# A change to a kernel

A Trainium2 kernel in Tile. Each change is traced through the code before it is run; then its result is given, and at the end why.

## The inputs

From the reference program:

~~~python
D_MODEL = 1024
BATCH = 1
SEQ = 512
DEPTH = 2
N_A_LAYERS = DEPTH // 2
N_B_LAYERS = DEPTH - N_A_LAYERS
GDN_HEADS = 8
GDN_DK = 128
GDN_DV = 128
GDN_QK_WIDTH = GDN_HEADS * GDN_DK
GDN_V_WIDTH = GDN_HEADS * GDN_DV
GDN_CONV = 4
GDN_CHUNK = 64
GDN_IN_WIDTH = 2 * GDN_QK_WIDTH + 2 * GDN_V_WIDTH + 2 * GDN_HEADS
FOX_HEADS = 16
FOX_HD = 64
FOX_WIDTH = FOX_HEADS * FOX_HD
FOX_QBLOCK = 128
KV_WIDTH = 2 * FOX_WIDTH + FOX_HEADS
D_FF = int(math.ceil(8 * D_MODEL / 3 / 256) * 256)
RMS_EPS = 1e-6
kernel_name = "yoco_gdn_fox_hybrid"
_drawn_inputs = setup_inputs
def setup_inputs(seed: int = 0) -> dict:
    key = jax.random.key(seed)
    ks = jax.random.split(key, 20)
    f32 = jnp.float32
    def w(k, shape, fan_in):
        return jax.random.normal(k, shape, f32) * (fan_in ** -0.5)
    def gain(k, shape):
        return 1.0 + 0.1 * jax.random.normal(k, shape, f32)
    x = jax.random.normal(ks[0], (BATCH, SEQ, D_MODEL), f32)
    a_init = jax.random.uniform(ks[9], (N_A_LAYERS, GDN_HEADS), f32, 1.0, 16.0)
    dt = jnp.exp(jax.random.uniform(ks[10], (N_A_LAYERS, GDN_HEADS), f32, math.log(1e-3), math.log(0.1)))
    return {
        "x": x,
        "pre_mix_norm": gain(ks[1], (DEPTH, D_MODEL)),
        "post_mix_norm": gain(ks[2], (DEPTH, D_MODEL)),
        "pre_ffn_norm": gain(ks[3], (DEPTH, D_MODEL)),
        "post_ffn_norm": gain(ks[4], (DEPTH, D_MODEL)),
        "w_ffn_in": w(ks[5], (DEPTH, D_MODEL, 2 * D_FF), D_MODEL),
        "w_ffn_out": w(ks[6], (DEPTH, D_FF, D_MODEL), D_FF),
        "gdn_w_in": w(ks[7], (N_A_LAYERS, D_MODEL, GDN_IN_WIDTH), D_MODEL),
        "gdn_conv": w(ks[8], (N_A_LAYERS, GDN_CONV, 2 * GDN_QK_WIDTH + GDN_V_WIDTH), GDN_CONV),
        "gdn_a_log": jnp.log(a_init),
        "gdn_dt_bias": dt + jnp.log(-jnp.expm1(-dt)),
        "gdn_out_norm": gain(ks[11], (N_A_LAYERS, GDN_DV)),
        "gdn_w_out": w(ks[12], (N_A_LAYERS, GDN_V_WIDTH, D_MODEL), GDN_V_WIDTH),
        "kv_norm": gain(ks[13], (D_MODEL,)),
        "w_kv": w(ks[14], (D_MODEL, KV_WIDTH), D_MODEL),
        "b_forget": 2.0 + 0.5 * jax.random.normal(ks[15], (FOX_HEADS,), f32),
        "fox_w_q": w(ks[16], (N_B_LAYERS, D_MODEL, FOX_WIDTH), D_MODEL),
        "fox_w_o": w(ks[17], (N_B_LAYERS, FOX_WIDTH, D_MODEL), FOX_WIDTH),
    }
def setup_inputs(seed=0):
    import zlib
    import numpy as np
    out = dict(_drawn_inputs(seed))
    spreads = {}
    factors = {}
    for name, (base, spread) in spreads.items():
        noise = np.random.default_rng([zlib.crc32(name.encode()), seed]).standard_normal(out[name].shape)
        drawn = base * np.exp(spread * noise) if base else spread * noise
        out[name] = __import__('jax').numpy.asarray(drawn.astype(out[name].dtype))
    for name, factor in factors.items():
        out[name] = (out[name] * factor).astype(out[name].dtype)
    return out
~~~

## The kernel

This version passes the check below. Parts that the changes do not touch are left out, as marked.

~~~python
from contextlib import ExitStack
import numpy as np
import concourse.bass as bass
import concourse.tile as tile
from concourse import mybir
from concourse._compat import with_exitstack
from concourse.tensor_handle import DRamTensorHandle, PSumTensorHandle, SBTensorHandle
F32 = mybir.dt.float32
F32R = mybir.dt.float32r
BF16 = mybir.dt.bfloat16
AF = mybir.ActivationFunctionType
ALU = mybir.AluOpType
AX = mybir.AxisListType
P = 128
T = 512
D = 1024
KT = D // P
NC = T // P
GH = 8
FH = 16
DFF = 2816
FT = DFF // P
EPS = 1e-6
NEG = -1e30
ORDERED = {mybir.EngineType.PE, mybir.EngineType.DVE, mybir.EngineType.Activation, mybir.EngineType.Pool,
           mybir.EngineType.SP}
SLACK = 0.1
NEVER = 1e9
class Tile:
    def __init__(self, tag, index, pool, shape, dt, name, kw):
        self.tag, self.index, self.name, self.tile = tag, index, name, None
        self.before, self.last, self.cells, self.uses, self.first = None, None, {}, [], None
        space = str(pool.space)
        handle = PSumTensorHandle if bass.MemoryType.PSUM in space else DRamTensorHandle if bass.MemoryType.DRAM in space else SBTensorHandle
        self.proto = handle(name, shape, dt).ap()
        self.make = lambda: pool.tile(shape, dt, name=name, **kw)
    def real(self):
        if self.tile is None:
            self.tile = self.make()
        return self.tile
class View:
    def __init__(self, tensor, steps, proto):
        self.tensor, self.steps, self.proto = tensor, steps, proto
    def __getattr__(self, name):
        if name in ("rearrange", "bitcast", "unsqueeze", "broadcast_to"):
            return lambda *a, **k: View(self.tensor, (*self.steps, (name, a, k)), getattr(self.proto, name)(*a, **k))
        return getattr(self.proto, name)
    def __getitem__(self, key):
        return View(self.tensor, (*self.steps, ("__getitem__", (key,), {})), self.proto[key])
    def real(self):
        v = self.tensor.real()
        for name, a, k in self.steps:
            v = getattr(v, name)(*a, **k)
        return v
    def cells(self):
        (row, n), *dims = self.proto.ap
        key = (self.proto.offset, self.proto.ap, self.proto.dtype)
        if key not in CELLS:
            b = 2 if self.proto.dtype == BF16 else 4
            at = np.zeros(1, int) + self.proto.offset % row
            for step, count in dims:
                at = (at[:, None] + step * np.arange(count)[None]).reshape(-1)
            cols = np.unique(at * b // 128)
            p0 = self.proto.offset // row
            CELLS[key] = [(q, int(c)) for q in range(p0 // 32, (p0 + n - 1) // 32 + 1) for c in cols]
        return CELLS[key]
CELLS = {}
class Item:
    def __init__(self, eng, call, op, args, kw, plan):
        self.eng, self.call, self.op, self.args, self.kw = eng, call, op, args, kw
        self.on = "SP" if op == "dma_start" else eng
        self.busy, self.late, self.shares, self.outs, self.ins, self.grid = plan.noted
        self.step = plan.step
    def issue(self):
        real = lambda v: v.real() if isinstance(v, View) else v
        self.call(*[real(v) for v in self.args], **{k: real(v) for k, v in self.kw.items()})
class Group:
    def __init__(self, index, item):
        self.index, self.on, self.items, self.busy = index, item.on, [item], item.busy
        self.late, self.shares, self.grid = item.late, item.shares, item.grid
        self.before, self.after = {}, {}
def change(old, new):
    if None in (old, new) or old == new:
        return 0.0
    return 0.09 if new[0] and not old[0] else 0.05 if old[1:] != new[1:] else 0.0
class Plan:
    def __init__(self):
        self.free = dict.fromkeys(("PE", "DVE", "ACT", "POOL", "SP"), 0.0)
        self.written, self.read = {}, {}
        self.base, self.tags, self.bufs, self.held = {}, {}, {}, set()
        self.shared, self.finish, self.grid = [], 0.0, None
        self.items, self.step = [], 0
    def now(self):
        return self.free["PE"]
    def idle_until(self, t):
        self.free["PE"] = max(self.free["PE"], t)
    def engine(self, eng, name):
        plan = self
        class Planned:
            def __getattr__(self, op):
                def emit(*args, **kw):
                    plan.note(name, op, args, kw)
                    plan.items.append(Item(name, getattr(eng, op), op, args, kw, plan))
                return emit
        return Planned()
    def tile(self, tag, bufs, pool, shape, dt, name):
        names = self.tags.setdefault(tag or name, [])
        self.bufs[tag or name] = bufs
        assert len(names) < bufs or names[-bufs].name not in self.held, (tag, names[-bufs].name)
        at = 0.0
# ... lines 111 to 121 left out
    def parts(ap):
        row, *dims = ap.ap
        lo = ap.offset % row[0] if row[0] else ap.offset
        hi = lo + sum(max(0, step) * (n - 1) for step, n in dims)
        return range(lo // P, hi // P + 1)
    def hold(self, t, on=True):
        (self.held.add if on else self.held.discard)(t.tensor.name)
    def drop(self, t):
        self.read[t.tensor.name] = {0: 0.0}
    def slot(self, tag):
        names = self.tags.get(tag, [])
        bufs = self.bufs.get(tag, 0)
        if len(names) < bufs or not bufs:
            return 0.0
        old = names[-bufs].name
        if not self.read.get(old) or old in self.held:
            return NEVER
        return max(v for d in (self.written, self.read) for v in d.get(old, {}).values())
    def ready(self, *aps):
        t = 0.0
        for ap in aps:
            name = ap.tensor.name
            d = self.written.get(name, {})
            t = max([t, self.base.get(name, 0.0)] + [d.get(i, 0.0) for i in self.parts(ap)])
        return t
# ... lines 147 to 150 left out
        psum = any(bass.MemoryType.PSUM in str(a.space) for a in ins)
# ... lines 152 to 244 left out
        same = g and it.on == "PE" == g.on and it.step == g.items[-1].step and it.grid == g.grid
# ... lines 246 to 252 left out
        def after(other, lat):
            if other is not g:
                follow[other] = max(follow.get(other, -1.0), lat)
# ... lines 256 to 314 left out
        at, e = best
# ... lines 316 to 341 left out
def ordered(items):
# ... lines 343 to 355 left out
    SCH=(groups,start)
    return sorted(groups, key=lambda g: (start[g], g.index)), start
ROUNDS = 4
STAY = 0.0
LOG = []
# ... lines 361 to 381 left out
):
    nc = tc.nc
    plan = Plan()
    PE, DVE, ACT, POOL, SP = (
# ... lines 386 to 388 left out
    def pool(name, bufs=1, **kw):
        return ctx.enter_context(tc.tile_pool(name=name, bufs=bufs, **kw))
# ... lines 391 to 395 left out
    kpool = pool("work")
    spool = pool("small")
    psum = pool("psum", space=bass.MemoryType.PSUM)
    dram = pool("dram", space=bass.MemoryType.DRAM)
    counter = [0]
    def nm(s):
        counter[0] += 1
        return f"{s}_{counter[0]}"
    def t2(tag, bufs, dt=F32, p=None):
        return plan.tile(tag, bufs, (p or kpool), [P, T], dt, nm(tag))
    def a_tile():
        return t2("a", 8, p=apool)
    def w_tile():
        return t2("w", 8)
    def h_pair(dt=F32R):
        return plan.tile("h", 8, hpool, [P, 2, T], dt, nm("h"))
    def b_pair(dt=F32R):
        return plan.tile("b", 23, bpool, [P, 2, T], dt, nm("b"))
    def small(shape, tag, bufs, dt=F32):
        return plan.tile(tag, bufs, spool, shape, dt, nm(tag))
    def bank(tag, bufs):
        return plan.tile(tag, bufs, psum, [P, T], F32, nm(tag))
    def prj():
        return bank("prj", 3)
    def mid():
        return bank("mid", 2)
    def sm():
        return bank("sm", 2)
    def obank():
        return bank("ob", 1)
    def f(ap):
        return ap.bitcast(F32)
    def ck(c, n=P):
        return slice(c * n, (c + 1) * n)
    cst_sb = plan.tile(None, 1, const, [P, 2, P], F32, "cst_sb")
# ... lines 431 to 433 left out
    gains_sb = plan.tile(None, 1, const, [P, gains.shape[1]], F32, "gains_sb")
    heads_sb = plan.tile(None, 1, const, [P, 32], F32, "heads_sb")
    conv_sb = plan.tile(None, 1, const, [P, 24, 4], F32, "conv_sb")
    def gain(i, kt):
        return gains_sb[:, i * KT + kt : i * KT + kt + 1]
    PRE_MIX, POST_MIX, PRE_FFN, POST_FFN, KVN = 0, 2, 4, 6, 8
    onorm = gains_sb[:, 9 * KT : 9 * KT + 1]
    identb = plan.tile(None, 1, const, [P, P], BF16, "identb")
    negb = plan.tile(None, 1, const, [P, P], BF16, "negb")
    negq = plan.tile(None, 1, const, [P, P], BF16, "negq")
    SLR = plan.tile(None, 1, const, [P, P], F32R, "SLR")
    ones = plan.tile(None, 1, const, [P, P], F32, "ones")
    mhalf = plan.tile(None, 1, const, [P, NC], F32, "mhalf")
    phalf = plan.tile(None, 1, const, [P, NC], F32, "phalf")
    junk0 = plan.tile(None, 1, const, [P, 1], F32, "junk0")
# ... lines 449 to 451 left out
    def signal(name, after=0.0):
        signals[name] = max(plan.now(), current[0][5], plan.finish)
    def spawn(gen, prio=0.0):
        tasks.append([prio, len(tasks), plan.now(), gen, (), 0.0])
# ... lines 456 to 470 left out
        live = tasks
# ... lines 472 to 501 left out
    def land(pieces=1):
        i = len(landed)
        src, n, _, cols, _, _ = seq[i]
        t = plan.tile("wf", 4, wpool, [P, KT, P], F32, nm("wf"))
        landed.append(t)
        step = n // pieces
        return [lambda k=k: SP.dma_start(out=t[:, k : k + step, :cols], in_=src[:, k : k + step])
                for k in range(0, n, step)]
    def halve(pieces=1, act=ACT, dve=None):
# ... lines 511 to 515 left out
        else:
            hi = plan.tile("wh", 4, wpool, [P, KT, P], F32R, nm("wh"))
# ... lines 518 to 520 left out
        elif not thin:
            lo = plan.tile("wl", 4, wpool, [P, KT, P], F32R, nm("wl"))
# ... lines 523 to 530 left out
        def piece(k):
            a, h, l = (w[:, k : k + step, :cols] for w in (t, hi, lo))
            act.activation(h, a, AF.Copy)
            (dve or eng).tensor_tensor(out=l, in0=a, in1=f(h), op=ALU.subtract)
# ... lines 535 to 537 left out
    def landing():
        while len(landed) < min(used[0] + 5 + AHEAD, len(ready) + 4, len(seq)):
            for go in land():
                go()
    def next_halves():
        i = len(ready)
        landing()
        late = plan.free["DVE"] - plan.now()
        slow = late > 4.0 and used[0] < i and "n0.rs0" in signals
        for go in halve(dve=POOL if slow else DVE):
            go()
        landing()
        signal(f"half{i}")
    def halver():
        while len(ready) < len(seq):
            i = len(ready)
            if seq[i][5]:
                yield ("#b",)
            elif len(ring) > 3:
                yield (f"left{ring[-4]}",)
            yield (lambda: 0.0 if used[0] >= i else min(plan.free["DVE"], plan.free["POOL"]) - 0.4,)
            if len(ready) == i:
                next_halves()
    def calm(x=0.3):
        return lambda: plan.free["DVE"] - x
    def unit():
        i = used[0]
        used[0] += 1
        while len(ready) <= i:
            next_halves()
        landing()
        return ready[i]
    def spent(hi, n):
        i = index[hi.tensor.name]
        left[i] -= n
        if not left[i]:
            signals[f"left{i}"] = plan.now()
    MM = 0.216
    def product(ps, w, k, xp, first, last, tok=slice(0, T)):
        hi, lo = w
        PE.matmul(ps, lhsT=hi[:, k], rhs=xp[:, 0, tok], start=first, stop=False)
        PE.matmul(ps, lhsT=lo[:, k], rhs=xp[:, 0, tok], start=False, stop=False)
        PE.matmul(ps, lhsT=hi[:, k], rhs=xp[:, 1, tok], start=False, stop=last)
        spent(hi, tok.stop - tok.start)
    def thin_product(ps, w, k, xp):
        for i in range(2):
            PE.matmul(ps[0:32], lhsT=w[:, k], rhs=xp[:, i], start=k == 0 and i == 0, stop=k == KT - 1 and i == 1)
        spent(w, T)
    def products(ps, w, h, n=KT, first=True, last=True, tok=slice(0, T)):
        for k in range(n):
            yield (max(plan.base[ps.tensor.name], plan.ready(w[0][:, k], w[1][:, k], h[k][:, 0, tok], h[k][:, 1, tok])),)
            product(ps, w, k, h[k], first and k == 0, last and k == n - 1, tok)
    def split(pair, src):
        ACT.activation(pair[:, 0], src, AF.Copy)
        DVE.tensor_tensor(out=pair[:, 1], in0=src, in1=f(pair[:, 0]), op=ALU.subtract)
    HALF = (slice(0, T // 2), slice(T // 2, T))
    def accumulate(acc, src, k, tok, act=ACT, dve=DVE):
        sq = w_tile() if k else acc
        act.activation(sq[:, tok], src, AF.Square)
        if k:
            dve.tensor_tensor(out=acc[:, tok], in0=acc[:, tok], in1=sq[:, tok], op=ALU.add)
    def token_sums(ps, src, chunks):
        for c in chunks:
            PE.matmul(ps[:, c : c + 1], lhsT=src[:, ck(c)], rhs=ones[:, 0:1], start=True, stop=True)
    def token_rsqrt(acc, tok, r, use):
# ... lines 603 to 606 left out
        token_sums(ps, acc, cs)
        m = small([P, NC], "tokr", 4)
        DVE.tensor_scalar(out=m[:, sl], in0=ps[:, sl], scalar1=1.0 / D, scalar2=EPS, op0=ALU.mult, op1=ALU.add)
        POOL.tensor_tensor(out=r[:, sl], in0=m[:, sl], in1=mhalf[:, sl], op=ALU.pow)
# ... lines 611 to 615 left out
    def halves_of(x, k, sets, hs, tok, act=ACT, dve=DVE):
        for (g, _), h in zip(sets, hs):
            hi, lo, src = h[k][:, 0, tok], h[k][:, 1, tok], x[k][:, tok]
            act.activation(hi, src, AF.Copy, scale=gain(g, k))
            dve.scalar_tensor_tensor(out=lo, in0=src, scalar=gain(g, k), in1=f(hi), op0=ALU.mult, op1=ALU.subtract)
    class Norm:
        def __init__(self, name, sets):
            self.name, self.sets = name, sets
            self.h = [[alloc() for _ in range(KT)] for _, alloc in sets]
            self.acc, self.rs, self.r = w_tile(), w_tile(), small([P, NC], "tokn", 2)
        def factor(self, i, tok):
            def use(ps):
                ACT.activation(self.rs[:, tok], ps, AF.Copy)
            yield from token_rsqrt(self.acc, tok, self.r, use)
            signal(f"{self.name}.rs{i}")
    def boundary(i, x, mix, acc, g, norm):
        tok = HALF[i]
        r = small([P, NC], "tokp", 2)
        banks = []
        yield from token_rsqrt(acc, tok, r, banks.append)
# ... lines 636 to 649 left out
    def statistics(i, x, norm):
        tok = HALF[i]
        yield (calm(),)
        for k in range(KT):
            accumulate(norm.acc, x[k][:, tok], k, tok)
            yield (calm(),)
        yield from norm.factor(i, tok)
        if len(norm.sets) > 1:
            for k in range(KT):
                yield (calm(),)
                halves_of(x, k, norm.sets[1:], norm.h[1:], tok)
            signal(f"{norm.name}.g{i}")
    def mix_tiles():
        pairs = [b_pair(F32) for _ in range(KT // 2)]
        return [pairs[o // 2][:, o % 2] for o in range(KT)]
    def parts(n):
        return [range(k, min(k + KT, n)) for k in range(0, n, KT)]
# ... lines 667 to 671 left out
        def evac(o, ps, tok):
            if added:
                DVE.tensor_tensor(out=mix[o][:, tok], in0=ps[:, tok], in1=mix[o][:, tok], op=ALU.add)
                accumulate(acc, mix[o][:, tok], o, tok)
            else:
                accumulate(acc, ps[:, tok], o, tok)
                ACT.activation(mix[o][:, tok], ps[:, tok], AF.Copy)
# ... lines 679 to 711 left out
    TAIL = 3
    AHEAD = 3
    def add(w, eng, n=KT, cols=P, thin=False, ahead=False):
        seq.append((w, n, eng, cols, thin, ahead))
    def out_units(w, k0, nk, eng, tail=True):
        def one(o, e=None):
            for r in parts(nk):
                add(w[o][:, k0 + r[0] : k0 + r[-1] + 1], e or eng(), len(r))
        for o in range(KT - TAIL if tail else KT):
            one(o)
        if tail:
            for o in range(KT - TAIL, KT):
                one(o, DVE)
# ... lines 725 to 740 left out
    def set_aside(pss):
        raw = [b_pair(F32) for _ in range((len(pss) + 1) // 2)]
        raw = [raw[i // 2][:, i % 2] for i in range(len(pss))]
        for t, ps in zip(raw, pss):
            ACT.activation(t, ps, AF.Copy)
        return raw
# ... lines 747 to 760 left out
    def token_logits(ps, norm, dst, n=2):
        rows = w_tile()
        m = n * 16
        DVE.tensor_tensor(out=rows[0:m], in0=ps[0:m], in1=norm.rs[0:m], op=ALU.mult)
        yield ("done", "#sm")
        ps = sm()
        for c in range(NC):
            PE.transpose(ps[:, ck(c, m)], rows[0:m, ck(c)], ident[0:m, 0:m])
        part = ps[:, 0 : NC * m].rearrange("p (c i h) -> p c i h", i=n, h=16)
        DVE.tensor_copy(dst, part[:, :, 0])
        if n == 2:
            DVE.tensor_tensor(out=dst, in0=part[:, :, 1], in1=dst, op=ALU.add)
    def sc(name, dt=F32):
        return plan.tile(None, 1, const, [P, NC, GH], dt, name)
    beta, g, eG, eGn, egl, w_t, u_t, q_t = (sc(n) for n in ("beta", "g", "eG", "eGn", "egl", "w_t", "u_t", "q_t"))
    ghl = plan.tile(None, 1, const, [P, 2, NC, GH], F32R, "ghl")
    EG, KA, og = [], [], [None] * GH
    diag = []
    def blocks():
        return b_pair(F32).rearrange("p a (b c) -> p (a b) c", c=32)
    def gates(ps, n0):
        yield ("n0.rs0",)
        ba = small([P, NC, 16], "ba", 1)
        yield from token_logits(ps, n0, ba, 1)
        ealog = small([P, GH], "ealog", 1)
        ACT.activation(ealog, heads_sb[:, 0:8], AF.Exp)
        ta = small([P, NC, GH], "sp", 5)
        DVE.tensor_tensor(
            out=ta, in0=ba[:, :, 8:16], in1=heads_sb[:, 8:16].unsqueeze(1).broadcast_to([P, NC, GH]), op=ALU.add
        )
        softplus_parts(g, ta, lambda: small([P, NC, GH], "sp", 5), ACT, DVE)
        DVE.scalar_tensor_tensor(
            out=g, in0=g, scalar=-1.0, in1=ealog.unsqueeze(1).broadcast_to([P, NC, GH]), op0=ALU.mult, op1=ALU.mult
# ... lines 794 to 802 left out
        ps = sm()
        PE.matmul(ps[:, 0:32], lhsT=U, rhs=gflat, start=True, stop=True)
        PE.matmul(ps[:, 32:64], lhsT=ones, rhs=gflat, start=True, stop=True)
        ACT.activation(eG.rearrange("p c h -> p (c h)"), ps[:, 0:32], AF.Exp)
        DVE.tensor_scalar(out=eGn, in0=eG, scalar1=-1.0, scalar2=None, op0=ALU.mult)
        ACT.activation(egl.rearrange("p c h -> p (c h)"), ps[:, 32:64], AF.Exp)
        Ub = U.unsqueeze(1).unsqueeze(1).broadcast_to([P, 2, NC, P])
        def steps(hd):
            u2 = b_pair()
            DVE.tensor_tensor(
                out=u2.rearrange("p i (c t) -> p i c t", t=P), in0=Ub,
                in1=f(ghl)[:, :, :, hd : hd + 1].broadcast_to([P, 2, NC, P]), op=ALU.mult,
            )
            return u2
        u2 = [steps(0), steps(1)]
        for hd in range(GH):
            if hd % 2 == 0:
                EG.append(b_pair(F32))
            yield ("#mid", plan.ready(u2[hd]))
            ps = mid()
            PE.matmul(ps, lhsT=SLR, rhs=u2[hd][:, 0], start=True, stop=False)
            PE.matmul(ps, lhsT=SLR, rhs=u2[hd][:, 1], start=False, stop=False)
            PE.matmul(ps, lhsT=identb, rhs=negb.unsqueeze(1).broadcast_to([P, NC, P]), start=False, stop=True)
            ACT.activation(EG[hd // 2][:, hd % 2], ps, AF.Exp)
            if hd + 2 < GH:
                u2.append(steps(hd + 2))
        signal("E")
    def conv_taps(ps, rs, i, dst):
        raw = ps
        if rs is not None:
            yield ("#a",)
            raw = a_tile()
            DVE.tensor_tensor(out=raw, in0=ps, in1=rs, op=ALU.mult)
            plan.hold(ps, False)
        ACT.activation(dst, raw, AF.Copy, scale=conv_sb[:, i, 3:4])
        for s in (1, 2, 3):
            yield (calm(),)
            DVE.scalar_tensor_tensor(
                out=dst[:, s:], in0=raw[:, : T - s], scalar=conv_sb[:, i, 3 - s : 4 - s], in1=dst[:, s:],
                op0=ALU.mult, op1=ALU.add,
            )
        plan.hold(ps, False)
    def k_post(hd, ps, rs):
        kT = KA[hd // 2][0][:, hd % 2]
        AT = KA[hd // 2][1][:, hd % 2]
        yield ("n0.rs0",) if rs is not None else (calm(),)
        yield from conv_taps(ps, rs, 8 + hd, kT)
        yield ("E",)
        ACT.activation(kT, kT, AF.Silu)
        yield ("#a",)
        sq = a_tile()
        ACT.activation(sq, kT, AF.Square)
        yield (plan.ready(sq), "#sm")
        ps2 = sm()
        token_sums(ps2, sq, range(NC))
        se = small([P, NC], "se", 2)
        DVE.tensor_scalar(out=se, in0=ps2[:, 0:NC], scalar1=EPS, scalar2=None, op0=ALU.add)
        POOL.tensor_tensor(out=u_t[:, :, hd], in0=se, in1=phalf, op=ALU.pow)
        DVE.reciprocal(out=w_t[:, :, hd], in_=se)
        DVE.tensor_tensor(out=w_t[:, :, hd], in0=w_t[:, :, hd], in1=beta[:, :, hd], op=ALU.mult)
        yield ("#mid",)
        ps = mid()
        for c in range(NC):
            PE.matmul(ps[:, ck(c)], lhsT=kT[:, ck(c)], rhs=kT[:, ck(c)], start=True, stop=True)
        DVE.tensor_tensor(out=AT, in0=ps, in1=EG[hd // 2][:, hd % 2], op=ALU.mult)
        for c in range(NC):
            ACT.activation(AT[:, ck(c)], AT[:, ck(c)], AF.Copy, scale=w_t[:, c, hd : hd + 1])
        for b in range(4):
            rows = slice(b * 32, b * 32 + 32)
            src = AT[rows].rearrange("p (c t) -> p c t", t=P)[:, :, b * 32 : b * 32 + 32]
            dst = diag[0][rows, hd * 4 : hd * 4 + 4]
            if b % 2:
                DVE.tensor_copy(dst, src)
            else:
                ACT.activation(dst, src, AF.Copy)
        signal(f"A{hd}")
    def inverse():
        yield tuple(f"A{hd}" for hd in range(GH))
        A_l = blocks()
        DVE.transpose(A_l.rearrange("p s c -> p c s"), diag[0].rearrange("p g c -> p c g"))
        Tl = blocks()
        DVE.memset(Tl, 0.0)
        DVE.memset(Tl.rearrange("p a b -> p (a b)")[:, 0 : 32 * 32 : 33], 1.0)
        yield ("done",)
        for s in range(31):
            n, m = 31 - s, s + 1
            pr = small([P, 256], "pr", 1)[:, : n * m].rearrange("p (n m) -> p n m", m=m)
            DVE.tensor_tensor(
                out=pr, in0=A_l[:, s, s + 1 :].unsqueeze(2).broadcast_to([P, n, m]),
                in1=Tl[:, s : s + 1, 0:m].broadcast_to([P, n, m]), op=ALU.mult,
            )
            DVE.tensor_tensor(out=Tl[:, s + 1 :, 0:m], in0=Tl[:, s + 1 :, 0:m], in1=pr, op=ALU.subtract)
            yield ("done",)
        TTd = blocks()
        DVE.transpose(TTd.rearrange("p g c -> p c g"), Tl)
        Td = blocks()
        DVE.transpose(Td.rearrange("p g s -> p s g"), Tl.rearrange("p c s -> p s c"))
        yield ("done",)
        for q in range(4):
            into_place(q, TTd)
            spawn(merge(q, Td), -2.5)
            yield (calm(),)
    def into_place(q, TTd):
        AT2 = KA[q][1].rearrange("p h (c t) -> p (h c) t", t=P)
        for b in range(4):
            rows = slice(b * 32, b * 32 + 32)
            DVE.tensor_copy(AT2[rows, :, b * 32 : b * 32 + 32], TTd[rows, q * 8 : q * 8 + 8])
    def merge(q, Td):
        if q:
            yield (f"o{2 * q - 2}",)
        tn = a_tile().rearrange("p (c s) -> p c s", s=64)
        POOL.memset(tn[0:32, :, 32:64], 0.0)
        AT2 = KA[q][1].rearrange("p h (c t) -> p (h c) t", t=P)
        gs = slice(q * 8, q * 8 + 8)
        for b in range(3):
            rows = slice(b * 32, b * 32 + 32)
            o = 32 if b == 1 else 0
            ACT.activation(tn[rows, :, o : o + 32], Td[rows, gs], AF.Copy)
        yield ("done", "#mid")
        X = w_tile().rearrange("p (g s) -> p g s", s=64)
        ps = mid().rearrange("p (g s) -> p g s", s=64)
        for g8 in range(8):
            for p0 in (0, 64):
                PE.matmul(ps[p0 + 32 : p0 + 64, g8, 0:32], lhsT=AT2[p0 : p0 + 32, g8, p0 + 32 : p0 + 64],
                          rhs=tn[p0 : p0 + 32, g8, 0:32], start=True, stop=True)
        for p0 in (0, 64):
            DVE.tensor_copy(X[p0 + 32 : p0 + 64, :, 0:32], ps[p0 + 32 : p0 + 64, :, 0:32])
        yield ("done", "#mid")
        ps = mid().rearrange("p (g s) -> p g s", s=64)
        for g8 in range(8):
            for p0 in (0, 64):
                PE.matmul(ps[p0 : p0 + 32, g8, 0:32], lhsT=X[p0 + 32 : p0 + 64, g8, 0:32],
                          rhs=AT2[p0 + 32 : p0 + 64, g8, p0 + 32 : p0 + 64], start=True, stop=True)
            PE.matmul(ps[32:64, g8, 0:32], lhsT=AT2[32:64, g8, 32:64], rhs=X[32:64, g8, 0:32], start=True, stop=True)
        for p0 in (0, 64):
            ACT.activation(AT2[p0 : p0 + 32, :, p0 + 32 : p0 + 64], ps[p0 : p0 + 32, :, 0:32], AF.Copy, scale=-1.0)
        ACT.activation(tn[32:64, :, 0:32], ps[32:64, :, 0:32], AF.Copy, scale=-1.0)
        yield ("done", "#mid")
        ps = mid().rearrange("p (g s) -> p g s", s=64)
        for g8 in range(8):
            PE.matmul(ps[64:128, g8], lhsT=AT2[0:64, g8, 64:128], rhs=tn[0:64, g8], start=True, stop=True)
        X = w_tile().rearrange("p (g s) -> p g s", s=64)
        DVE.tensor_copy(X[64:128], ps[64:128])
        yield ("done", "#mid")
        ps = mid().rearrange("p (g s) -> p g s", s=64)
        for g8 in range(8):
            PE.matmul(ps[0:64, g8], lhsT=X[64:128, g8], rhs=AT2[64:128, g8, 64:128], start=True, stop=True)
        ACT.activation(AT2[0:64, :, 64:128], ps[0:64], AF.Copy, scale=-1.0)
        signal(f"T{q}")
    Q, V, Z = {}, {}, []
    def q_post(hd, ps, rs):
        kT, E = KA[hd // 2][0][:, hd % 2], EG[hd // 2][:, hd % 2]
        pq = b_pair(F32)
        qT, PT = pq[:, 0], pq[:, 1]
        Q[hd] = (qT, PT)
        yield (calm(),)
        yield from conv_taps(ps, rs, hd, qT)
        ACT.activation(qT, qT, AF.Silu)
        yield ("#a",)
        sq = a_tile()
        ACT.activation(sq, qT, AF.Square)
        yield (plan.ready(qT), "#mid")
        ps = mid()
        for c in range(NC):
            PE.matmul(ps[:, ck(c)], lhsT=kT[:, ck(c)], rhs=qT[:, ck(c)], start=True, stop=True)
        DVE.tensor_tensor(out=PT, in0=ps, in1=E, op=ALU.mult)
        yield (plan.ready(sq), "#sm")
        ps = sm()
        token_sums(ps, sq, range(NC))
        DVE.tensor_scalar(
            out=q_t[:, :, hd], in0=ps[:, 0:NC], scalar1=EPS * P, scalar2=EPS * EPS * P, op0=ALU.mult, op1=ALU.add
        )
        signal(f"q{hd}")
    def v_post(hd, ps, rs):
        yield (calm(), "#a")
        vT = a_tile()
        yield from conv_taps(ps, rs, 16 + hd, vT)
        ACT.activation(vT, vT, AF.Silu)
        yield ("done", "#mid")
        ps = mid()
        for c in range(NC):
            PE.transpose(ps[:, ck(c)], vT[:, ck(c)], ident)
        vu = w_tile()
        for c in range(NC):
            ACT.activation(vu[:, ck(c)], ps[:, ck(c)], AF.Copy, scale=u_t[:, c, hd : hd + 1])
        V[hd] = vu
        signal(f"v{hd}", 2.0)
    def z_post(hd, ps, rs):
        if hd % 2 == 0:
            Z.append(b_pair(F32))
        zs = Z[hd // 2][:, hd % 2]
        if rs is not None:
            DVE.tensor_tensor(out=zs, in0=ps, in1=rs, op=ALU.mult)
            plan.hold(ps, False)
        yield ("E",)
        ACT.activation(zs, ps if rs is None else zs, AF.Silu)
        plan.hold(ps, False)
        signal(f"z{hd}", 2.0)
    def recurrence(hd):
        kT, AT, E = KA[hd // 2][0][:, hd % 2], KA[hd // 2][1][:, hd % 2], EG[hd // 2][:, hd % 2]
        yield (f"T{hd // 2}", f"q{hd}", f"v{hd}") + ((f"s{hd - 1}",) if hd else ()) + ("#mid",)
        qT, PT = Q[hd]
        vu = V[hd]
        ps = mid()
        for c in range(NC - 1):
            PE.transpose(ps[:, ck(c)], kT[:, ck(c)], ident)
        kd = w_tile()
        for c in range(NC - 1):
            DVE.tensor_scalar(
                out=kd[:, ck(c)], in0=ps[:, ck(c)], scalar1=E[:, c * P + P - 1 : c * P + P], scalar2=None, op0=ALU.mult
            )
        ms = small([P, NC], "ms", 2)
        junk = small([P, P], "junk", 1)
        o = w_tile()
        S = None
        for c in range(NC):
            rhs = vu[:, ck(c)]
            if S is not None:
                yield (plan.ready(S), "#sm", "#ob")
                ps = sm()
                PE.matmul(ps[:, :P], lhsT=kT[:, ck(c)], rhs=S, start=True, stop=True)
                rhs = small([P, P], "rhs", 2)
                DVE.scalar_tensor_tensor(
                    out=rhs, in0=ps[:, :P], scalar=eGn[:, c, hd : hd + 1], in1=vu[:, ck(c)], op0=ALU.mult, op1=ALU.add
                )
                ps = obank()
                PE.matmul(ps[:, :P], lhsT=qT[:, ck(c)], rhs=S, start=True, stop=True)
                ACT.activation(o[:, ck(c)], ps[:, :P], AF.Copy, scale=eG[:, c, hd : hd + 1])
            yield (plan.ready(rhs), "#sm")
            ps = sm()
            PE.matmul(ps[:, :P], lhsT=AT[:, ck(c)], rhs=rhs, start=True, stop=True)
            y = small([P, P], "y", 2)
            ACT.activation(y, ps[:, :P], AF.Copy, scale=w_t[:, c, hd : hd + 1])
            yield (plan.ready(y), "#sm", "#ob")
            if c < NC - 1:
                ps = sm()
                PE.matmul(ps[:, :P], lhsT=kd[:, ck(c)], rhs=y, start=True, stop=True)
                S2 = small([P, P], "S", 3)
                if S is None:
                    DVE.tensor_copy(S2, ps[:, :P])
                else:
                    DVE.scalar_tensor_tensor(
                        out=S2, in0=S, scalar=egl[:, c, hd : hd + 1], in1=ps[:, :P], op0=ALU.mult, op1=ALU.add
                    )
            ps = obank()
            PE.matmul(ps[:, :P], lhsT=PT[:, ck(c)], rhs=y, start=True, stop=True)
            if S is None:
                DVE.tensor_copy(o[:, ck(c)], ps[:, :P])
            else:
                DVE.tensor_tensor(out=o[:, ck(c)], in0=ps[:, :P], in1=o[:, ck(c)], op=ALU.add)
            ACT.activation(junk, o[:, ck(c)], AF.Square, accum_out=ms[:, c : c + 1])
            S = S2
        signal(f"s{hd}")
        DVE.scalar_tensor_tensor(
            out=ms, in0=ms, scalar=1.0 / P, in1=q_t[:, :, hd], op0=ALU.mult, op1=ALU.add
        )
        fo = small([P, NC], "fo", 2)
        POOL.tensor_tensor(out=fo, in0=ms, in1=mhalf, op=ALU.pow)
        for c in range(NC):
            DVE.tensor_scalar(out=o[:, ck(c)], in0=o[:, ck(c)], scalar1=fo[:, c : c + 1], scalar2=None, op0=ALU.mult)
        signal(f"o{hd}", 0.0)
        yield (f"z{hd}", "done", "#mid")
        ps = mid()
        for c in range(NC):
            PE.transpose(ps[:, ck(c)], o[:, ck(c)], ident)
        t = a_tile()
        DVE.scalar_tensor_tensor(out=t, in0=ps, scalar=onorm, in1=Z[hd // 2][:, hd % 2], op0=ALU.mult, op1=ALU.mult)
        og[hd] = b_pair()
        yield (calm(),)
        split(og[hd], t)
        signal(f"og{hd}", 2.0)
    F1 = FT - KT
    def ffn_main(x, layer, norm, norm_of=None):
        h = norm.h[0]
        acts = []
        held = {}
        mix = None
        def done(j, ps):
            if j % 2 == 0:
                s = w_tile()
                DVE.tensor_tensor(out=s, in0=ps, in1=norm.rs, op=ALU.mult)
                ACT.activation(s, s, AF.Silu)
                held[0] = s
            else:
                u = w_tile()
                DVE.tensor_tensor(out=u, in0=ps, in1=norm.rs, op=ALU.mult)
                DVE.tensor_tensor(out=u, in0=u, in1=held[0], op=ALU.mult)
                a = b_pair()
                split(a, u)
                acts.append(a)
        raw = yield from first_units(norm)
        wait = f"{norm.name}.rs1"
        todo = list(enumerate(raw))
        for j in range(len(raw), 2 * (F1 if norm_of else FT)):
            yield ("#prj",)
            ps = prj()
            yield from products(ps, unit(), h)
            if j < len(raw) + 2 and signals.get(wait, 1e9) > plan.now():
                todo.append((j, *set_aside([ps])))
                continue
            todo.append((j, ps))
            yield (wait,)
            for e in todo:
                done(*e)
            todo = []
        if not norm_of:
            return (yield from last_products(acts, x))
        mix = mix_tiles()
        for o in range(KT):
            yield ("#prj",)
            ps = prj()
            for r in parts(F1):
                yield from products(ps, unit(), [acts[k] for k in r], len(r), r[0] == 0, r[-1] == F1 - 1)
            ACT.activation(mix[o], ps, AF.Copy)
        del acts[:]
        for j in range(2 * F1, 2 * FT):
            yield ("#prj",)
            ps = prj()
            yield from products(ps, unit(), h)
            done(j, ps)
        return (yield from out_products(acts, POST_FFN + layer, (), lambda: x, norm_of, mix))
    def turned(x, xt):
        for c in range(NC):
            for i in range(2):
                yield (calm(), "#mid")
                ps = mid()
                for k in range(KT // 2):
                    PE.transpose(ps[:, ck(k)], x[i * KT // 2 + k][:, ck(c)], ident)
                ACT.activation(xt[c][:, i], ps, AF.Copy)
    def last_products(ops, x):
        xt = [h_pair(F32) for _ in range(NC)]
        row = h_pair(F32)
        SP.dma_start(out=row, in_=gain_row)
        mix = [h_pair(F32) for _ in range(NC // 2)]
        mean = small([P, NC], "mean", 1)
        spawn(turned(x, xt), -1)
        def sums(c, ps):
            t = small([P, 1], "ss", 4)
            ACT.activation(w_tile(), ps, AF.Square, accum_out=t)
            return t
        def first_half(c, ps):
            m = mix[c // 2][:, c % 2]
            t = sums(c, ps)
            DVE.tensor_tensor(out=m, in0=ps, in1=row[:, 0], op=ALU.mult)
            DVE.tensor_scalar(out=mean[:, c : c + 1], in0=t, scalar1=1.0 / D, scalar2=EPS, op0=ALU.mult, op1=ALU.add)
        def second_half(c, ps):
            m = w_tile()
            t = sums(c, ps)
            DVE.tensor_tensor(out=m, in0=ps, in1=row[:, 1], op=ALU.mult)
            r = small([P, 1], "rr", 4)
            DVE.scalar_tensor_tensor(out=r, in0=t, scalar=1.0 / D, in1=mean[:, c : c + 1], op0=ALU.mult, op1=ALU.add)
            POOL.tensor_tensor(out=r, in0=r, in1=mhalf[:, 0:1], op=ALU.pow)
            for i, a in enumerate((mix[c // 2][:, c % 2], m)):
                o = xt[c][:, i]
                DVE.scalar_tensor_tensor(out=o, in0=a, scalar=r, in1=o, op0=ALU.mult, op1=ALU.add)
                SP.dma_start(out=out[:, c, i * T : i * T + T], in_=o)
        for i, use in enumerate((first_half, second_half)):
            pss = []
            for c in range(NC):
                if i:
                    yield ("#mid" if c < 2 else "#sm",)
                    pss.append(mid() if c < 2 else sm())
                else:
                    yield ("#prj" if c < 3 else "#ob",)
                    pss.append(prj() if c < 3 else obank())
            for us in [[u] for u in range(FT // 2 - 3)] + [list(range(FT // 2 - 3, FT // 2))]:
                ws = [unit() for _ in us]
                for c in range(NC):
                    for u, w in zip(us, ws):
                        for j in range(2):
                            hi, lo = (v.rearrange("p (a b) c -> p a (b c)", a=2)[:, j] for v in w)
                            k = 2 * u + j
                            yield (plan.ready(hi, lo, ops[k][:, 0, ck(c)], ops[k][:, 1, ck(c)]),)
                            for n, (x2, m) in enumerate(((0, hi), (0, lo), (1, hi))):
                                PE.matmul(pss[c], lhsT=ops[k][:, x2, ck(c)], rhs=m,
                                          start=k == 0 and n == 0, stop=k == FT - 1 and n == 2)
                            spent(w[0], T)
                    if us[-1] == FT // 2 - 1:
                        use(c, pss[c])
    spf = plan.tile(None, 1, const, [P, NC, FH], F32, "spf")
    oT = [None] * (FH // 2)
    K, Qf, Vf = {}, {}, {}
    crow = [None]
    def forget(ps, norm):
        fl = small([P, NC, FH], "fl", 2)
        yield from token_logits(ps, norm, fl)
        DVE.scalar_tensor_tensor(
            out=fl, in0=fl, scalar=-1.0, in1=heads_sb[:, 16:32].unsqueeze(1).broadcast_to([P, NC, FH]),
            op0=ALU.mult, op1=ALU.subtract,
        )
        softplus_parts(spf, fl, lambda: small([P, NC, FH], "sp2", 4))
        yield ("done", "#sm")
        ps = sm()
        PE.matmul(ps[:, : NC * FH], lhsT=U, rhs=spf.rearrange("p c h -> p (c h)"), start=True, stop=False)
        for c in range(NC - 1):
            PE.matmul(ps[:, (c + 1) * FH : NC * FH], lhsT=ones, rhs=spf[:, c : c + 1].broadcast_to([P, NC - 1 - c, FH]),
                      start=False, stop=c == NC - 2)
        ncum = small([P, NC, FH], "fl", 2)
        DVE.tensor_copy(ncum.rearrange("p c h -> p (c h)"), ps[:, : NC * FH])
        yield ("done", "#mid")
        ps = mid()
        for c in range(NC):
            PE.transpose(ps[0:FH, ck(c)], ncum[:, c], ident)
        rows = b_pair()
        split(rows[0:FH], ps[0:FH])
        crow[0] = plan.tile(None, 1, dram, [FH, 2, T], F32, "crow")
        SP.dma_start(out=crow[0], in_=f(rows[0:FH]))
        signal("crow")
    HEAD = (slice(0, 64), slice(64, 128))
    def operand_tiles():
        for par in range(2):
            pairs = [h_pair(), h_pair()]
            ones_q, gates_k = (list(t[:, j] for j in range(2)) for t in pairs)
            for j in range(2):
                POOL.memset(f(ones_q[j]), 0.0)
                POOL.memset(f(gates_k[j]), 0.0)
                o = 64 * (1 - j)
                POOL.memset(f(ones_q[j][o : o + 2]), 1.0)
            QZ.append(ones_q)
            KL.append(gates_k)
    QZ, KL = [], []
    def fk_post(pr, ps, rs):
        kf = w_tile()
        DVE.tensor_tensor(out=kf, in0=ps, in1=rs, op=ALU.mult)
        yield ("crow",) + ((f"as{pr - 2}",) if pr > 1 else ())
        kk = b_pair()
        kl = KL[pr % 2]
        for j in range(2):
            o = 64 * (1 - j)
            SP.dma_start(out=f(kl[j][o : o + 2]), in_=crow[0][2 * pr + j])
            ACT.activation(kk[HEAD[j], j], kf[HEAD[j]], AF.Copy)
            ACT.activation(kk[HEAD[1 - j], j], kf[HEAD[j]], AF.Copy)
            DVE.tensor_tensor(out=kl[j][HEAD[j]], in0=kf[HEAD[j]], in1=f(kk[HEAD[j], j]), op=ALU.subtract)
        K[pr] = kk
        signal(f"fk{pr}", 4.0)
    def fq_post(pr, ps, rs):
        qf = w_tile()
        DVE.scalar_tensor_tensor(out=qf, in0=ps, scalar=0.125, in1=rs, op0=ALU.mult, op1=ALU.mult)
        qq = b_pair()
        for j in range(2):
            ACT.activation(qq[HEAD[j], j], qf[HEAD[j]], AF.Copy)
            DVE.tensor_tensor(out=qq[HEAD[1 - j], j], in0=qf[HEAD[j]], in1=f(qq[HEAD[j], j]), op=ALU.subtract)
        Qf[pr] = qq
        signal(f"fq{pr}", 3.5)
# ... lines 1247 to 1267 left out
    def attention(pr):
# ... lines 1269 to 1274 left out
        for i in reversed(range(NC)):
            n = (i + 1) * P
            pp = b_pair(F32)
            m = small([P, 8], "m", 4)
            pss = []
            for j in range(2):
# ... lines 1281 to 1323 left out
    def eng():
        phase[0] += 1
        return POOL if phase[0] % 3 == 0 else DVE
    def eng_mix():
        phase[0] += 1
        return DVE if phase[0] % 3 == 0 else POOL
    GDN_ORDER = [("k", i) for i in range(5)] + [("z", 0), ("k", 5), ("z", 1), ("k", 6), ("z", 2), ("k", 7)]
    GDN_ORDER += [("z", i) for i in range(3, GH)]
    for hd in range(GH):
        GDN_ORDER += [("q", hd), ("v", hd)]
    for kind, hd in GDN_ORDER:
# ... lines 1335 to 1338 left out
    def ffn_units(layer):
        if layer:
            for j in range(2 * FT):
                add(w_ffn_in[layer, j], DVE, ahead=j < AHEAD)
            for u in range(FT):
                add(w_down[u], DVE)
            return
        for i in range(2):
            for j in range(2 * F1 * i, 2 * (FT if i else F1)):
                add(w_ffn_in[layer, j], DVE if j < 4 else eng(), ahead=j < AHEAD)
            out_units(w_ffn_out[layer], F1 * i, FT - F1 if i else F1, eng, i == 1)
# ... lines 1350 to 1399 left out
        def first_factor():
            yield from n0.factor(0, full)
# ... lines 1402 to 1416 left out
        def operand():
            return (hs, None) if signals.get("n0.s", NEVER) <= plan.now() + 1.0 else (n0.h[0], n0.rs)
# ... lines 1419 to 1423 left out
        for kind, hd in GDN_ORDER:
# ... lines 1425 to 1446 left out
        def reload():
            for k in range(KT):
                t = a_tile()
                ACT.dma_start(out=t, in_=xT[:, k])
                x.append(t)
        yield tuple(f"og{i}" for i in range(GH - 1))
        def get_x():
            if not x:
                reload()
            return x
# ... lines 1457 to 1469 left out
        def queries():
            yield ("n2.rs1", "n2.g0", "n2.g1")
            for pr, t in enumerate(qs):
                fq_post(pr, t, n2.rs)
                yield (calm(),)
# ... lines 1475 to 1501 left out
def layout(x, pre_mix_norm, post_mix_norm, pre_ffn_norm, post_ffn_norm, w_ffn_in, w_ffn_out, gdn_w_in, gdn_conv,
           gdn_a_log, gdn_dt_bias, gdn_out_norm, gdn_w_out, kv_norm, w_kv, b_forget, fox_w_q, fox_w_o):
    c = np.ascontiguousarray
    def cols(w):
        k, m = w.shape
        return c(w.reshape(k // P, P, m // P, P).transpose(2, 1, 0, 3))
    def parts(v):
        return v.reshape(-1, P).T
    def rep(v):
        return np.broadcast_to(v[None], (P, v.shape[0]))
# ... lines 1512 to 1514 left out
    cst = np.stack([s == t, s <= t, s > t, np.where(s > t, NEG, 0.0), np.where(s < t, NEG, 0.0)]).astype(np.float32).transpose(1, 0, 2)
    small = np.stack([gdn_w_in[0][:, 4 * D :], w_kv[:, 2 * D :]])
    ffn_in = []
    for w in w_ffn_in:
        b = cols(w)
        ffn_in.append(np.stack([b[:FT], b[FT:]], 1).reshape(2 * FT, P, KT, P))
    return {
# ... lines 1522 to 1525 left out
        "heads": c(np.concatenate([rep(gdn_a_log[0]), rep(gdn_dt_bias[0]), rep(b_forget)], 1)),
        "w_small": c(small.reshape(2, KT, P, 16).transpose(0, 2, 1, 3)),
        "w_gdn": cols(gdn_w_in[0][:, : 4 * D]),
        "w_gdn_out": cols(gdn_w_out[0]),
# ... lines 1530 to 1538 left out
def program(arrays):
    import concourse.bacc as bacc
    nc = bacc.Bacc("TRN2", target_bir_lowering=False, num_devices=1, dynamic_dma_scratch_size=2048)
    args = [
        nc.dram_tensor(f"in_{n}_dram", a.shape, mybir.dt.from_np(a.dtype), kind="ExternalInput").ap()
        for n, a in arrays.items()
    ]
    args.append(nc.dram_tensor("out_0_dram", (P, NC, D), F32, kind="ExternalOutput").ap())
    with tile.TileContext(nc) as tc:
        trunk(tc, *args)
    return nc
def kernel(**inputs):
    from concourse.bass_utils import run_bass_kernel_spmd
    arrays = layout(**{n: np.asarray(a) for n, a in inputs.items()})
    nc = program(arrays)
    r = run_bass_kernel_spmd(nc, [{f"in_{n}_dram": a for n, a in arrays.items()}], core_ids=[0])
    got = r.results[0]["out_0_dram"]
    return np.ascontiguousarray(got.transpose(1, 0, 2).reshape(1, T, D))
~~~

## The check

Each version is built for the chip and then run in the instruction-level simulator with its race detector on. The run must end, and the outputs must be finite and agree with the reference within bounds. A version can fail by a data race, a semaphore race, a deadlock, NaN or inf, wrong values, a read of memory that it has not written, or a refusal by the build. The simulator fills memory that was never written with NaN and refuses most reads of bytes that still belong to an earlier tile. Tile gives a tile its slot at its first write; tiles of one tag take their slots in the order in which the code first writes them, while other ready work may be reordered; a deadlock over slots is found when the kernel is built.

## Change 1, to the kernel above

~~~diff
--- before.py
+++ after.py
@@ -1000,7 +1000,7 @@
         signal(f"z{hd}", 2.0)
     def recurrence(hd):
         kT, AT, E = KA[hd // 2][0][:, hd % 2], KA[hd // 2][1][:, hd % 2], EG[hd // 2][:, hd % 2]
-        yield (f"T{hd // 2}", f"q{hd}", f"v{hd}") + ((f"s{hd - 1}",) if hd else ()) + ("#mid",)
+        yield (f"T{hd // 2}", f"q{hd}", f"v{hd}") + ((f"s{hd - 2}",) if hd > 1 else ()) + ("#mid",)
         qT, PT = Q[hd]
         vu = V[hd]
         ps = mid()
@@ -1011,8 +1011,8 @@
             DVE.tensor_scalar(
                 out=kd[:, ck(c)], in0=ps[:, ck(c)], scalar1=E[:, c * P + P - 1 : c * P + P], scalar2=None, op0=ALU.mult
             )
-        ms = small([P, NC], "ms", 2)
-        junk = small([P, P], "junk", 1)
+        ms = small([P, NC], "ms", 3)
+        junk = small([P, P], "junk", 2)
         o = w_tile()
         S = None
         for c in range(NC):
@@ -1021,7 +1021,7 @@
                 yield (plan.ready(S), "#sm", "#ob")
                 ps = sm()
                 PE.matmul(ps[:, :P], lhsT=kT[:, ck(c)], rhs=S, start=True, stop=True)
-                rhs = small([P, P], "rhs", 2)
+                rhs = small([P, P], "rhs", 3)
                 DVE.scalar_tensor_tensor(
                     out=rhs, in0=ps[:, :P], scalar=eGn[:, c, hd : hd + 1], in1=vu[:, ck(c)], op0=ALU.mult, op1=ALU.add
                 )
@@ -1031,13 +1031,13 @@
             yield (plan.ready(rhs), "#sm")
             ps = sm()
             PE.matmul(ps[:, :P], lhsT=AT[:, ck(c)], rhs=rhs, start=True, stop=True)
-            y = small([P, P], "y", 2)
+            y = small([P, P], "y", 3)
             ACT.activation(y, ps[:, :P], AF.Copy, scale=w_t[:, c, hd : hd + 1])
             yield (plan.ready(y), "#sm", "#ob")
             if c < NC - 1:
                 ps = sm()
                 PE.matmul(ps[:, :P], lhsT=kd[:, ck(c)], rhs=y, start=True, stop=True)
-                S2 = small([P, P], "S", 3)
+                S2 = small([P, P], "S", 5)
                 if S is None:
                     DVE.tensor_copy(S2, ps[:, :P])
                 else:
~~~

### Trace

1. The diff, hunk by hunk.
 - Start wait of `recurrence(hd)`: `s{hd-1}` if `hd` becomes `s{hd-2}` if `hd > 1`. Touches the generator's start condition only.
 - Tag `ms`: 2 to 3 slots of [128,4] fp32. Tag `junk`: 1 to 2 of [128,128] fp32.
 - Tag `rhs`: 2 to 3.
 - Tag `y`: 2 to 3.
 - Tag `S`: 3 to 5.
 Engines, operands, shapes and PSUM tags are unchanged.

2. Meaning of the start wait. `signal(name)` writes a planned time into `signals`, a Python dict; `yield (...)` holds a generator back while the plan is built. No hardware semaphore is behind `s{hd}`. Tile derives device ordering from accesses to tiles, so removing the wait removes no semaphore. What changes is the emission order: heads 0 and 1 may interleave, while head 2 needs `s0`, head 3 needs `s1`.

3. Who writes what head 1 reads? `T0` covers `AT` of heads 0 and 1 through `KA[0]`; `q1` is signalled after `Q[1]`, PT and `q_t[:, :, 1]`; `v1` after `V[1]`. All remain in the tuple. `eG`, `eGn`, `egl`, `w_t` are read by columns, and the state `S` is a local variable per generator, starting at `None`. So head 1 needs nothing from head 0's state.

4. Trips by hand. Per head, `S2` is allocated at c=0,1,2: 3 tiles; `rhs` at c=1,2,3: 3; `y` four times; `ms` and `junk` once. At c=3 the `if c < NC - 1` is false, `S = S2` rebinds the old one harmlessly.

5. Can an interleaved head evict a live tile? `S`: each head holds at most the old state and the new state, so 4 with two heads; 5 slots. But allocation is round by order: could one head allocate many while the other stalls holding one? Head 0 stalls with S allocated at c=0, head 1 allocates three, head 0's c=1 makes the fifth tile; fifth still uses a free slot. If head 1 finishes, `s1` is given, yet head 2 needs `s0`, which head 0 has not given. Head 3 waits on `s1` but could start while head 2 is stalled: tag `S` then holds head 0's one S beside head 3's.

6. Does that sequence occur? Head 3 also needs `q3`, `v3`, `T1`, and `T1` waits: `merge(q)` yields `o{2*q-2}`, so `T1` needs `o0`, which follows `s0`. Head 3 thus cannot start with head 0 stalled. For later pairs, `T2` needs `o2` and `T3` needs `o4`: heads 4 and 5 follow head 2, heads 6 and 7 follow head 4. Head 3 may lag while 4 starts (`s2`), but 5 needs `s3`. Head 2 may start with head 1 stalled: head 1 can hold one old S while head 2 allocates three; head 3 needs `s1`; head 4 needs `T2`, `s2`, `q4` and `v4`; and an unstarted 3 holds nothing. Could 1 stall while 2, 4 and 6 run? `T2` needs `o2` and `s2` only; so on the `T` and `s` signals alone, yes, though head 4 also waits on `q4` and `v4`.

7. Is such a stall plausible? Head 1's steps wait on `plan.ready(...)`, `#sm` and `#ob`, all shared with head 2. A stall across a whole head would need the scheduler to starve it; the selection lines in `run` are left out. The pass of each chain is latency bound, so roughly alternate progress is expected.

8. `rhs` with 3 slots: each head uses one at a time, from its DVE write to the matmul after the next yield. With two heads, two live. A third allocation is fine; a fourth needs one of the first three to have been read. For the first to be still unread then, head 0 would need to be held at `yield (plan.ready(rhs), "#sm")` through three of head 1's trips. `y`: same count, live from ACT write to the `PT` matmul; three slots.

9. `o` comes from `w_tile`, 8 slots, and lives from the head's start through the `PE.transpose` after `z{hd}`. `kd` and `vu` share that tag. For two heads open: `vu` 2, `kd` 2, `o` 2, plus the merges' `X`, and later `vu` tiles of `v_post`. Does a ninth `w` allocation come while the first is unread? `V[hd]` is allocated in q, v order, and `v_post` has no `#w` wait. Before, the recurrence held three at once plus pending `vu`. Now head 0's `o` can be older by head 1's `kd` and `o` while further `vu` and `X` tiles are taken: o0, kd1, o1, X, X, vu2, vu3, X, then a ninth needs a slot while o0 still holds one.

10. Does that become fatal? The scheduling and cost code is partly left out, and Tile places each tile at its first write with order per tag kept. The run of step 9 needs about eight further `w` allocations before head 0's last transpose. The `yield` on `z0`, `done`, `#mid` is short, since the z units precede q in `GDN_ORDER`. No printed line shows that run.

11. PSUM. `sm` has 2 banks, `ob` 1. Between each `sm()` or `obank()` and its evacuation there is no `yield`, for example `ps = obank()`, matmul, `ACT.activation(o...)`. So heads cannot interleave inside a bank's use. `ps[:, :P]` matmuls are single start/stop groups. Closed.

12. `junk` is written only as the `activation` output and never read; `ms[:, c:c+1]` by `accum_out`, all four columns before the DVE read. `ms` lives until `POOL.tensor_tensor`, emitted without a yield after the loop; two open heads use two, three slots exist. Closed.

13. Space. Growth per partition: ms 16 (32 if padded), junk 512, rhs 512, y 512, S 1024: 2,576 to 2,592 bytes. Large tags: b 94,208, h 32,768, a and w 16,384 each, wf/wh/wl 49,152; 208,896. Printed constants come to about 5,250 and printed small tags before the change to about 8,450, total near 222,600. The Trainium skill's SBUF page gives 224 KiB active, 229,376; less `dynamic_dma_scratch_size=2048` that is 227,328. After the change about 225,190 stands, leaving near 2,140 bytes for any tiles whose lines are left out. It fits as printed, narrowly.

14. Weighing. No missing writer, unordered access or illegal operand appears. Ranked risks: space in unseen tiles (H), then a slot cycle in `w` or `S` under a lopsided interleave (D). The riskiest new access is the second head's `S2` write beside a live state, closed by five slots against two states per open head in the usual alternation. The forecast is a pass, with moderate doubt.

Verdict before the run: it passes the check (chance of passing: 62 in 100).

### Result

The version passed the check.

## Why change 1 passed

A near version deadlocked:

~~~text
DeadlockException: Deadlock detected!
Tile wf_395_1847 (needed by I-1848, InstDMACopy from kernel.py::76) is waiting for a slot of tag 'wf' of pool 'weights' (bufs=4); all of that tag's slots are held by wf_252_1480, wf_267_1543, wf_277_1684, wf_370_1717.
Tile junk_309_1793 (needed by I-1795, InstActivation from kernel.py::76) is waiting for a slot of tag 'junk' of pool 'small' (bufs=1); all of that tag's slots are held by junk_302_1760.
Tile ob_336_1823 (needed by I-1824, InstMatmult from kernel.py::76) is waiting for a slot of tag 'ob' of pool 'psum' (bufs=1); all of that tag's slots are held by ob_331_1809.
[cut]
~~~

From that version to this one:

~~~diff
--- before.py
+++ after.py
@@ -1013,5 +1013,5 @@
             )
         ms = small([P, NC], "ms", 3)
-        junk = small([P, P], "junk", 1)
+        junk = small([P, P], "junk", 2)
         o = w_tile()
         S = None
~~~

Each head's `junk` tile takes its slot at the c = 0 `ACT.activation(junk, o[:, ck(c)], AF.Square, accum_out=ms[:, c : c + 1])` and keeps it through the c = 3 one. `signal(f"s{hd}")` comes after that loop.

The old `s{hd - 1}` wait let one head at a time into the loop, so one slot sufficed. With `s{hd - 2}`, the even and odd heads form two chains, each with at most one head in the loop. Two `junk` tiles can be live, and `small([P, P], "junk", 2)` covers exactly that.

The near version differs only in that count. Its message has `junk_309_1793`, needed by the InstActivation I-1795, waiting on `junk_302_1760` with bufs=1. Each head makes one `junk` tile, so these are two heads, and the second head's first Square waits for the first head's last; that one is likely queued behind work that the waiting Square blocks. The ordering lines that would name that link are partly left out. The `ob` and `wf` entries are likely downstream of this cycle.

The rule, which the message fits, is that Tile releases a slot only after all accesses to its tile are done. Being write-only does not shorten that life. `S`, `rhs`, `y` and `ms` already had the larger counts in the near version.

On a chip. No chip run of this version is shown, and a pass in the simulator leaves that open.

The trace in hindsight. The pass was reached without the deciding count. Step 12 closed `junk` with "written only as the `activation` output and never read", which is true but says nothing of how long its slot is held; it counted slots for `ms` only. Step 6 had the facts needed: the waits leave one even and one odd head in the loop, hence two `junk` tiles for two slots. Step 14 instead named the `S2` write as the riskiest.

Step 9's "Before, the recurrence held three at once plus pending `vu`" is false: `signal(f"s{hd}")` comes before the wait on `z{hd}` and the last transposes of `o`, so under the old wait too head 1 could take its `kd` and `o` while head 0's `o` was live. Recounting gives growth of 2,576 bytes (2,592 padded) and large tags of 208,896.

Steps 7 and 10 rested on unseen scheduling lines, and step 11's "cannot interleave" on written order, while `ordered` sorts groups again. The result settles, for this build, the doubts over space and the `w` and `S` slots.

To carry over. When a start wait is loosened so that two loop bodies overlap, count the live tiles of every tag from first write to last access, including write-only scratch written on each trip, against that tag's slots.
